# Moving the low-half split of the convolved activations to the Pool engine, and evacuating the first gate tiles of the recurrent layer's output gate early on the Vector engine

A Trainium2 kernel in raw Bass, reviewed for correctness before it was run.

## The reference

~~~python
import math, functools
import jax, jax.numpy as jnp
from jax import lax
import numpy as np
D_MODEL = 1024
BATCH = 1
SEQ = 512
DEPTH = 2
DEC_BATCH = 8
DEC_SEQ = 1
PAST_LEN = 256
PAGE_SIZE = 128
N_EVEN = (DEPTH + 1) // 2
N_ODD = DEPTH // 2
H_A = 4
DK_A = 64
DV_A = 2 * DK_A
Q_BLOCK = 128
H_B = 4
DK_B = 64
DV_B = 128
MLSTM_CHUNK = 128
GATE_CAP = 15.0
D_RNN = 1280
N_BLK = 5
BW = D_RNN // N_BLK
CONV_W = 4
LRU_C = 8.0
D_FF = -(-8 * D_MODEL // (3 * 256)) * 256
ALPHA = (2.0 * DEPTH) ** 0.25
BETA = (8.0 * DEPTH) ** -0.25
ALIBI_SLOPES = np.array([2.0 ** (-8.0 * (h + 1) / H_A) for h in range(H_A)], np.float32)
EVEN_SIZES = [H_A * 2 * DK_A, H_A * 2 * DK_A, H_A * DV_A, H_B * DK_B, H_B * DK_B, H_B * DV_B, H_B * DV_B, H_B, H_B]
EVEN_SPLITS = np.cumsum(EVEN_SIZES)[:-1].tolist()
P_EVEN = sum(EVEN_SIZES)
D_MIX_EVEN = H_A * DV_A + H_B * DV_B
kernel_name = "hybrid_diffattn_mlstm_rglru_decoder_step"
def layer_norm(x, g, b, eps=1e-5):
    xf = x.astype(jnp.float32)
    mu = xf.mean(-1, keepdims=True)
    var = jnp.square(xf - mu).mean(-1, keepdims=True)
    return ((xf - mu) * lax.rsqrt(var + eps) * g + b).astype(x.dtype)
def rms_norm(x, g, eps=1e-5):
    xf = x.astype(jnp.float32)
    return (xf * lax.rsqrt(jnp.mean(xf * xf, -1, keepdims=True) + eps) * g).astype(x.dtype)
def diff_attn_prompt(q, k, v, lam):
    bsz, t_len = q.shape[:2]
    n_qb = t_len // Q_BLOCK
    qf = q.astype(jnp.float32) * (DK_A ** -0.5)
    kf = k.astype(jnp.float32)
    vf = v.astype(jnp.float32)
    q_blocks = qf.reshape(bsz, n_qb, Q_BLOCK, H_A, 2, DK_A).transpose(1, 0, 2, 3, 4, 5)
    k_pos = jnp.arange(t_len)
    slopes = jnp.asarray(ALIBI_SLOPES)[:, None, None, None]
    def one_block(args):
        q_blk, blk = args
        q_pos = blk * Q_BLOCK + jnp.arange(Q_BLOCK)
        dist = q_pos[:, None] - k_pos[None, :]
        s = jnp.einsum('bqhjd,bshjd->bhjqs', q_blk, kf)
        s = s - slopes * dist.astype(jnp.float32)
        s = jnp.where(dist >= 0, s, -jnp.inf)
        p = jax.nn.softmax(s, axis=-1)
        w = p[:, :, 0] - lam * p[:, :, 1]
        return jnp.einsum('bhqs,bshv->bqhv', w, vf)
    out = lax.map(one_block, (q_blocks, jnp.arange(n_qb)))
    return out.transpose(1, 0, 2, 3, 4).reshape(bsz, t_len, H_A, DV_A)
def diff_attn_sample(q, k_new, v_new, lam, k_past, v_past):
    past = k_past.shape[1]
    t_len = q.shape[1]
    qf = q.astype(jnp.float32) * (DK_A ** -0.5)
    slopes = jnp.asarray(ALIBI_SLOPES)[:, None, None, None]
    q_pos = past + jnp.arange(t_len)
    dist_past = (q_pos[:, None] - jnp.arange(past)[None, :]).astype(jnp.float32)
    dist_new = q_pos[:, None] - q_pos[None, :]
    s_past = jnp.einsum('bthjd,bshjd->bhjts', qf, k_past.astype(jnp.float32)) - slopes * dist_past
    s_new = jnp.einsum('bthjd,bshjd->bhjts', qf, k_new.astype(jnp.float32)) - slopes * dist_new.astype(jnp.float32)
    s_new = jnp.where(dist_new >= 0, s_new, -jnp.inf)
    p = jax.nn.softmax(jnp.concatenate([s_past, s_new], axis=-1), axis=-1)
    w = p[:, :, 0] - lam * p[:, :, 1]
    return (jnp.einsum('bhts,bshv->bthv', w[..., :past], v_past.astype(jnp.float32))
            + jnp.einsum('bhts,bshv->bthv', w[..., past:], v_new.astype(jnp.float32)))
def mlstm_chunk(carry, xs):
    c_prev, n_prev, m_prev = carry
    q, k, v, ig, lf = xs
    length = q.shape[2]
    b = jnp.cumsum(lf, axis=-1)
    causal = jnp.tril(jnp.ones((length, length), bool))
    d = jnp.where(causal, b[..., :, None] - b[..., None, :] + ig[..., None, :], -jnp.inf)
    inter = b + m_prev[..., None]
    m_t = jnp.maximum(inter, d.max(-1))
    w = jnp.exp(d - m_t[..., None])
    g_inter = jnp.exp(inter - m_t)
    s = jnp.einsum('bhtk,bhsk->bhts', q, k) * w
    num = jnp.einsum('bhts,bhsv->bhtv', s, v) + g_inter[..., None] * jnp.einsum('bhtk,bhvk->bhtv', q, c_prev)
    den = s.sum(-1) + g_inter * jnp.einsum('bhtk,bhk->bht', q, n_prev)
    h = num / jnp.maximum(jnp.abs(den), jnp.exp(-m_t))[..., None]
    g_tot = b[..., -1]
    dl = g_tot[..., None] - b + ig
    m_new = jnp.maximum(g_tot + m_prev, dl.max(-1))
    wl = jnp.exp(dl - m_new[..., None])
    decay = jnp.exp(g_tot + m_prev - m_new)
    c_new = decay[..., None, None] * c_prev + jnp.einsum('bhs,bhsv,bhsk->bhvk', wl, v, k)
    n_new = decay[..., None] * n_prev + jnp.einsum('bhs,bhsk->bhk', wl, k)
    return (c_new, n_new, m_new), h
def mlstm_sequence(q, k, v, ig, lf, c0, n0, m0, chunk):
    bsz, t_len = q.shape[:2]
    n_chunks = t_len // chunk
    def to_chunks(t):
        t = t.reshape((bsz, n_chunks, chunk) + t.shape[2:])
        return jnp.swapaxes(jnp.moveaxis(t, 1, 0), 2, 3)
    init = (c0.astype(jnp.float32), n0.astype(jnp.float32), m0.astype(jnp.float32))
    xs = (to_chunks(q), to_chunks(k), to_chunks(v), to_chunks(ig), to_chunks(lf))
    final, hs = lax.scan(mlstm_chunk, init, xs)
    hs = jnp.moveaxis(jnp.swapaxes(hs, 2, 3), 0, 1).reshape(bsz, t_len, H_B, DV_B)
    return hs, final
def causal_conv(x_ext, w, b):
    t_len = x_ext.shape[1] - (CONV_W - 1)
    y = b
    for j in range(CONV_W):
        y = y + w[j] * x_ext[:, j:j + t_len]
    return y
def linear_scan(a, b, h0):
    def combine(left, right):
        return left[0] * right[0], right[0] * left[1] + right[1]
    a_cum, b_cum = lax.associative_scan(combine, (a, b), axis=1)
    return a_cum * h0[:, None] + b_cum
def setup_inputs(seed: int = 0) -> dict:
    key = jax.random.key(seed)
    ks = iter(jax.random.split(key, 48))
    def nrm(shape, scale=1.0):
        return scale * jax.random.normal(next(ks), shape, jnp.float32)
    n_pages = PAST_LEN // PAGE_SIZE
    n_used = DEC_BATCH * n_pages
    n_pool = n_used + n_used // 4
    perm = jax.random.permutation(next(ks), n_pool)
    page_table = perm[:n_used].reshape(DEC_BATCH, n_pages).astype(jnp.int32)
    u_lru = jax.random.uniform(next(ks), (N_ODD, D_RNN), jnp.float32, 0.9, 0.999)
    a0 = u_lru ** (1.0 / LRU_C)
    lru_lambda = jnp.log(a0) - jnp.log1p(-a0)
    return {
        "x_prompt": nrm((BATCH, SEQ, D_MODEL)),
        "x_sample": nrm((DEC_BATCH, DEC_SEQ, D_MODEL)),
        "cache_k": nrm((N_EVEN, n_pool, PAGE_SIZE, H_A, 2, DK_A)),
        "cache_v": nrm((N_EVEN, n_pool, PAGE_SIZE, H_A, DV_A)),
        "state_C": nrm((N_EVEN, DEC_BATCH, H_B, DV_B, DK_B)),
        "state_n": nrm((N_EVEN, DEC_BATCH, H_B, DK_B)),
        "state_m": nrm((N_EVEN, DEC_BATCH, H_B)),
        "state_h": nrm((N_ODD, DEC_BATCH, D_RNN), 0.5),
        "state_conv": nrm((N_ODD, DEC_BATCH, CONV_W - 1, D_RNN)),
        "page_table": page_table,
        "c_prompt": nrm((BATCH, D_MODEL)),
        "c_sample": nrm((DEC_BATCH, D_MODEL)),
        "w_ada": nrm((DEPTH, D_MODEL, 6 * D_MODEL), 0.5 * D_MODEL ** -0.5),
        "b_ada": nrm((DEPTH, 6 * D_MODEL), 0.01),
        "ln_g": 1.0 + nrm((DEPTH, 2, D_MODEL), 0.01),
        "ln_b": nrm((DEPTH, 2, D_MODEL), 0.01),
        "w_in_even": nrm((N_EVEN, D_MODEL, P_EVEN), D_MODEL ** -0.5),
        "w_out_even": nrm((N_EVEN, D_MIX_EVEN, D_MODEL), BETA * D_MIX_EVEN ** -0.5),
        "lam": nrm((N_EVEN, 4, DK_A), 0.1),
        "attn_norm_g": 1.0 + nrm((N_EVEN, DV_A), 0.01),
        "mlstm_norm_g": 1.0 + nrm((N_EVEN, H_B, DV_B), 0.01),
        "b_i": nrm((N_EVEN, H_B), 0.1),
        "b_f": jax.random.uniform(next(ks), (N_EVEN, H_B), jnp.float32, 3.0, 6.0),
        "w_in_odd": nrm((N_ODD, D_MODEL, 2 * D_RNN), D_MODEL ** -0.5),
        "w_out_odd": nrm((N_ODD, D_RNN, D_MODEL), BETA * D_RNN ** -0.5),
        "conv_w": nrm((N_ODD, CONV_W, D_RNN), CONV_W ** -0.5),
        "conv_b": nrm((N_ODD, D_RNN), 0.01),
        "w_a": nrm((N_ODD, N_BLK, BW, BW), BW ** -0.5),
        "b_a": nrm((N_ODD, D_RNN), 0.01),
        "w_x": nrm((N_ODD, N_BLK, BW, BW), BW ** -0.5),
        "b_x": nrm((N_ODD, D_RNN), 0.01),
        "lru_lambda": lru_lambda,
        "w_ffn_in": nrm((DEPTH, D_MODEL, 2 * D_FF), D_MODEL ** -0.5),
        "w_ffn_out": nrm((DEPTH, D_FF, D_MODEL), BETA * D_FF ** -0.5),
    }
def reference(x_prompt, x_sample, cache_k, cache_v, state_C, state_n, state_m, state_h, state_conv, page_table,
              c_prompt, c_sample, w_ada, b_ada, ln_g, ln_b, w_in_even, w_out_even, lam, attn_norm_g, mlstm_norm_g,
              b_i, b_f, w_in_odd, w_out_odd, conv_w, conv_b, w_a, b_a, w_x, b_x, lru_lambda, w_ffn_in, w_ffn_out):
    f32 = jnp.float32
    def modulations(c, li):
        mod = jax.nn.silu(c) @ w_ada[li] + b_ada[li]
        return jnp.split(mod[:, None, :], 6, axis=-1)
    def post_norm(x, sub, gate, li, j):
        return layer_norm(ALPHA * x + (1.0 + gate) * sub, ln_g[li, j], ln_b[li, j])
    def even_mixer(u, li, attend, c0, n0, m0, chunk):
        e = li // 2
        bsz, t_len, _ = u.shape
        aq, ak, av, bq, bk, bv, bo, bi, bf = jnp.split(u @ w_in_even[e], EVEN_SPLITS, axis=-1)
        aq = aq.reshape(bsz, t_len, H_A, 2, DK_A)
        ak = ak.reshape(bsz, t_len, H_A, 2, DK_A)
        av = av.reshape(bsz, t_len, H_A, DV_A)
        lam_init = 0.8 - 0.6 * math.exp(-0.3 * li)
        lp = lam[e].astype(f32)
        lam_val = jnp.exp(jnp.sum(lp[0] * lp[1])) - jnp.exp(jnp.sum(lp[2] * lp[3])) + lam_init
        a_out = attend(aq, ak, av, lam_val)
        a_out = rms_norm(a_out, attn_norm_g[e]) * (1.0 - lam_init)
        q = bq.reshape(bsz, t_len, H_B, DK_B).astype(f32) * (DK_B ** -0.5)
        k = bk.reshape(bsz, t_len, H_B, DK_B).astype(f32)
        v = bv.reshape(bsz, t_len, H_B, DV_B).astype(f32)
        ig = GATE_CAP * jnp.tanh((bi + b_i[e]).astype(f32) / GATE_CAP)
        lf = jax.nn.log_sigmoid((bf + b_f[e]).astype(f32))
        h, (c_n, n_n, m_n) = mlstm_sequence(q, k, v, ig, lf, c0, n0, m0, chunk)
        h = rms_norm(h, mlstm_norm_g[e]) * jax.nn.sigmoid(bo.astype(f32)).reshape(bsz, t_len, H_B, DV_B)
        mixed = jnp.concatenate([a_out.reshape(bsz, t_len, -1), h.reshape(bsz, t_len, -1)], axis=-1).astype(u.dtype)
        return mixed @ w_out_even[e], ak, av, c_n, n_n, m_n
    def odd_mixer(u, li, h0, conv0):
        o = li // 2
        bsz, t_len, _ = u.shape
        g, xr = jnp.split(u @ w_in_odd[o], 2, axis=-1)
        x_ext = jnp.concatenate([conv0.astype(xr.dtype), xr], axis=1)
        xc = causal_conv(x_ext, conv_w[o], conv_b[o]).astype(f32)
        xb = xc.reshape(bsz, t_len, N_BLK, BW)
        r = jax.nn.sigmoid(jnp.einsum('btnc,ncd->btnd', xb, w_a[o].astype(f32)).reshape(bsz, t_len, D_RNN) + b_a[o])
        i = jax.nn.sigmoid(jnp.einsum('btnc,ncd->btnd', xb, w_x[o].astype(f32)).reshape(bsz, t_len, D_RNN) + b_x[o])
        log_a = -LRU_C * r * jax.nn.softplus(-lru_lambda[o].astype(f32))
        a = jnp.exp(log_a)
        b = jnp.sqrt(-jnp.expm1(2.0 * log_a)) * (i * xc)
        h = linear_scan(a, b, h0.astype(f32))
        y = (h.astype(u.dtype) * jax.nn.gelu(g)) @ w_out_odd[o]
        return y, h[:, -1], x_ext[:, -(CONV_W - 1):]
    def ffn(u, li):
        gate, up = jnp.split(u @ w_ffn_in[li], 2, axis=-1)
        return (jax.nn.silu(gate) * up) @ w_ffn_out[li]
    xp, xs = x_prompt, x_sample
    bp, bs = xp.shape[0], xs.shape[0]
    k_p, v_p, k_s, v_s = [], [], [], []
    cp_l, np_l, mp_l, cs_l, ns_l, ms_l = [], [], [], [], [], []
    hp_l, convp_l, hs_l, convs_l = [], [], [], []
    for li in range(DEPTH):
        mod_p = modulations(c_prompt, li)
        mod_s = modulations(c_sample, li)
        up = xp * (1.0 + mod_p[1]) + mod_p[0]
        us = xs * (1.0 + mod_s[1]) + mod_s[0]
        if li % 2 == 0:
            e = li // 2
            yp, akp, avp, c_n, n_n, m_n = even_mixer(
                up, li, diff_attn_prompt,
                jnp.zeros((bp, H_B, DV_B, DK_B), f32), jnp.zeros((bp, H_B, DK_B), f32), jnp.zeros((bp, H_B), f32),
                MLSTM_CHUNK)
            k_p.append(akp.reshape(bp, -1, PAGE_SIZE, H_A, 2, DK_A))
            v_p.append(avp.reshape(bp, -1, PAGE_SIZE, H_A, DV_A))
            cp_l.append(c_n); np_l.append(n_n); mp_l.append(m_n)
            k_past = cache_k[e, page_table].reshape(bs, -1, H_A, 2, DK_A)
            v_past = cache_v[e, page_table].reshape(bs, -1, H_A, DV_A)
            attend_s = functools.partial(diff_attn_sample, k_past=k_past, v_past=v_past)
            ys, aks, avs, c_n, n_n, m_n = even_mixer(us, li, attend_s, state_C[e], state_n[e], state_m[e], xs.shape[1])
            k_s.append(aks); v_s.append(avs)
            cs_l.append(c_n); ns_l.append(n_n); ms_l.append(m_n)
        else:
            o = li // 2
            yp, h_n, conv_n = odd_mixer(up, li, jnp.zeros((bp, D_RNN), f32), jnp.zeros((bp, CONV_W - 1, D_RNN), xp.dtype))
            hp_l.append(h_n); convp_l.append(conv_n)
            ys, h_n, conv_n = odd_mixer(us, li, state_h[o], state_conv[o])
            hs_l.append(h_n); convs_l.append(conv_n)
        xp = post_norm(xp, yp, mod_p[2], li, 0)
        xs = post_norm(xs, ys, mod_s[2], li, 0)
        up = xp * (1.0 + mod_p[4]) + mod_p[3]
        us = xs * (1.0 + mod_s[4]) + mod_s[3]
        xp = post_norm(xp, ffn(up, li), mod_p[5], li, 1)
        xs = post_norm(xs, ffn(us, li), mod_s[5], li, 1)
    k_prompt = jnp.stack(k_p)
    v_prompt = jnp.stack(v_p)
    k_sample = jnp.stack(k_s)
    v_sample = jnp.stack(v_s)
    C_prompt, n_prompt, m_prompt = jnp.stack(cp_l), jnp.stack(np_l), jnp.stack(mp_l)
    C_sample, n_sample, m_sample = jnp.stack(cs_l), jnp.stack(ns_l), jnp.stack(ms_l)
    h_prompt, conv_prompt = jnp.stack(hp_l), jnp.stack(convp_l)
    h_sample, conv_sample = jnp.stack(hs_l), jnp.stack(convs_l)
    return (xp, xs, k_prompt, v_prompt, k_sample, v_sample, C_prompt, n_prompt, m_prompt,
            C_sample, n_sample, m_sample, h_prompt, conv_prompt, h_sample, conv_sample)
_drawn_inputs = setup_inputs
def setup_inputs(seed=0):
    import zlib
    import numpy as np
    out = dict(_drawn_inputs(seed))
    spreads = {}
    factors = {'ln_g': 2.728,
     'lam': 2.701,
     'attn_norm_g': 32.105,
     'mlstm_norm_g': 64.0,
     'b_a': 52.602,
     'b_x': 23.423,
     'ln_b': 4.361,
     'conv_b': 8.0}
    for name, (base, spread) in spreads.items():
        noise = np.random.default_rng([zlib.crc32(name.encode()), seed]).standard_normal(out[name].shape)
        drawn = base * np.exp(spread * noise) if base else spread * noise
        out[name] = __import__('jax').numpy.asarray(drawn.astype(out[name].dtype))
    for name, factor in factors.items():
        out[name] = (out[name] * factor).astype(out[name].dtype)
    return out
~~~

## The kernel before

This version passed the check below.

Parts that the change does not touch are left out, as marked.

~~~python
from contextlib import ExitStack
import math
import numpy as np
import concourse.bass as bass
from concourse import mybir
F32 = mybir.dt.float32
F32R = mybir.dt.float32r
I32 = mybir.dt.int32
ACT = mybir.ActivationFunctionType
ALU = mybir.AluOpType
AX = mybir.AxisListType
P = 128
D = 1024
KD = D // P
SEQ = 512
NS = 8
HALF = 256
HS = NS // 2
HT = HALF + HS
H = 4
DK = 64
DV = 128
DR = 1280
KR = DR // P
DFF = 2816
KF = DFF // P
KH = KF // 2
PAGE = 128
NPG = 2
NPOOL = 20
E_COLS = 3072
ALPHA = 4.0 ** 0.25
LAM_INIT = 0.2
BIG = 1e30
EPS = 1e-5
NRAW, NSPLIT, NGRP = 4, 2, 4
SLOT = 2048
STEPS, ADA_EARLY = 18, 6
C_ID, C_MASK, C_DIST, C_SEL, C_COMB, C_SLOPE, C_DROW, C_ADA = 0, 128, 640, 1152, 2176, 2240, 2241, 2498
C_SELV = 2507
C_END = 2571
# ... lines 42 to 64 left out
def plan():
# ... lines 66 to 71 left out
    def stage(name, n, k, m, uses):
        s = Stage(name, n, k, m, uses)
        s.c0, s.g0 = stage.c, one.g
        stage.c += n
        one.g += n * uses
# ... lines 77 to 137 left out
def trunk(nc, a, o):
    st, use, order = plan()
    def mod_use(s, c):
        return use[("mod", c)] if s.name == "ada1" else s.g0 + (2 * c - 1 if c else 0)
    def sel_use(s, c):
        if s.name == "ada1":
            return use[("sel", c)]
        return s.g0 + (2 * c + 2 if c < s.n - 1 else 2 * c + 1)
    chunk_stage = {}
    for s in order:
# ... lines 148 to 150 left out
    def chunk_last_use(c):
        s = chunk_stage[c]
        if s.name[:3] == "ada":
            return mod_use(s, c - s.c0)
        return s.g0 + (c - s.c0 + 1) * s.uses - 1
    def chunk_floats(c):
        s = chunk_stage[c]
        return s.k * s.m
    with ExitStack() as ctx:
        def sb(name, shape, dt=F32):
            return ctx.enter_context(nc.sbuf_tensor(name, shape, dt))
        def sem(name):
            return ctx.enter_context(nc.semaphore(name))
# ... lines 164 to 173 left out
        OT = sb("OT", [P, KR, 40])
        sp8 = sb("sp8", [P, 4, KR])
        bT = sb("bT", [P, 101])
        gA = sb("gA", [P, 1])
# ... lines 178 to 184 left out
        psig = sb("psig", [P, 1])
        xrS = sb("xrS", [P, KR, NS])
        pgt = sb("pgt", [P, 16], I32)
        mpv = sb("mpv", [P, H])
# ... lines 189 to 191 left out
        HTB = 2 * HT * 4
        cH = nc.alloc_sbuf_tensor_at("cH", [P, KD, 18], F32R, offset=base)
        OS = nc.alloc_sbuf_tensor_at("OS", [P, KR, 20], F32, offset=base)
        base += KR * 20 * 4
        smp = nc.alloc_sbuf_tensor_at("smp", [P, 20, NS], F32, offset=base)
        tS = nc.alloc_sbuf_tensor_at("tS", [P, 2, KR, NS], F32, offset=base)
        base += 20 * NS * 4
        def at(name, shape, off, dt=F32):
            return nc.alloc_sbuf_tensor_at(name, shape, dt, offset=base + off)
        O_U = 24 * HTB
        O_L = 40 * HTB
# ... lines 203 to 208 left out
        UH, UL = at("UH", [P, KD, 2, HT], O_U, F32R), at("UL", [P, KD, 2, HT], O_U + 8 * HTB, F32R)
        xtok = at("xtok", [P, 4, D], 0)
        RA, CR = at("RA", [P, D], 16384), at("CR", [P, D], 20480)
        RO = at("RO", [P, DR], 24576)
        BR, NR = at("BR", [P, P], 29696), at("NR", [P, P], 30208)
        lamr = at("lamr", [P, 272], 43 * HTB)
        proj = at("proj", [P, 24, 2, HT], 0)
        O_M = O_U
# ... lines 217 to 237 left out
        PT = [PTall[:, pt_off[i]:pt_off[i] + 512 - i * P] for i in range(4)]
# ... lines 239 to 256 left out
        O_S = 49664
        Sc = am("Sc", [P, NPG, 64], O_S)
        Pq = am("Pq", [P, 257], O_S + 512)
        s8 = am("s8", [P, 64], O_S + 1568)
        CqS = am("CqS", [P, NS, H], O_S + 1824)
        wTs = am("wTs", [P, 3, 32], O_S + 1952)
        pks = am("pks", [P, NS, 16], O_S + 2336)
        Comb = am("Comb", [P, 32], O_S + 2848)
        sm8 = am("sm8", [P, 96], O_S + 2976)
        np8 = am("np8", [P, 512], O_S + 3360)
        t32 = am("t32", [P, 2, 32], O_S + 5408)
        cfac = am("cfac", [P, 2, 32], O_S + 5664)
        rsS = am("rsS", [P, 8, 2, HS], O_S + 5920)
        MH, ML = at("MH", [P, 8, 2, HT], O_U, F32R), at("ML", [P, 8, 2, HT], O_U + 8 * HTB, F32R)
        rrh, rrl = at("rrh", [P, 2, HT], 6 * HTB, F32R), at("rrl", [P, 2, HT], 7 * HTB, F32R)
        mxb = [at(f"mxb{i}", [P, 2, HT], (8 + i) * HTB) for i in range(2)]
        HH, HL = at("HH", [P, KH, 2, HT], 0, F32R), at("HL", [P, KH, 2, HT], 11 * HTB, F32R)
        silb = [at(f"silb{i}", [P, 2, HT], O_L + (5 + i) * HTB) for i in range(2)]
        hb = [at(f"hb{i}", [P, 2, HT], O_L + (7 + i) * HTB) for i in range(2)]
        xr = at("xr", [P, KR, 2 * HT], 0)
        rT, qT = at("rT", [P, KR, 2, HT], 0), at("qT", [P, KR, 2, HT], 0)
        YH = at("YH", [P, KR, 2, HT], 0, F32R)
        xc = at("xc", [P, KR, 2, HT], 10 * HTB)
        XL, YL = at("XL", [P, KR, 2, HT], 10 * HTB, F32R), at("YL", [P, KR, 2, HT], 10 * HTB, F32R)
        isb = [at(f"isb{i}", [P, 2, HT], (20 + i) * HTB) for i in range(2)]
        asq = [at(f"asq{i}", [P, 2, HT], (22 + i) * HTB) for i in range(2)]
        OST = at("OST", [P, DR], 20 * HTB)
        XH, aT = at("XH", [P, KR, 2, HT], 40 * HTB, F32R), at("aT", [P, KR, 2, HT], 40 * HTB)
        gb = [at(f"gb{i}", [P, 2, HT], (50 + i) * HTB) for i in range(2)]
        ytok = [at(f"ytok{i}", [P, D], i * 4096) for i in range(4)]
        ysamp = at("ysamp", [P, D], 16384)
        xsm = at("xsm", [P, KD, NS], 20480)
        psum = [ctx.enter_context(nc.psum_tensor(f"ps{i}", [P, 2, 512], F32)) for i in range(NGRP)]
        raw_loaded = [sem(f"raw_loaded{i}") for i in range(NRAW)]
        hi_done, lo_done = sem("hi_done"), sem("lo_done")
        filled = sem("psum_filled")
        freed = [sem(f"psum_freed{i}") for i in range(NGRP)]
        consts_loaded, x_loaded, small_loaded = sem("consts_loaded"), sem("x_loaded"), sem("small_loaded")
        memset_done = sem("memset_done")
        silu_c, c_hi, c_lo = sem("silu_c"), sem("c_hi"), sem("c_lo")
        dve_step, act_step, pool_step = sem("dve_step"), sem("act_step"), sem("pool_step")
        d_ready, n_ready, u_ready = sem("d_ready"), sem("n_ready"), sem("u_ready")
        uhi_ready, ulo_ready, x_ready = sem("uhi_ready"), sem("ulo_ready"), sem("x_ready")
        z_ready, sq_ready, acc_step = sem("z_ready"), sem("sq_ready"), sem("acc_step")
        mu_ready, var_ready, sd_ready = sem("mu_ready"), sem("var_ready"), sem("sd_ready")
        sil_ready, h_ready, hhi_ready, hlo_ready = sem("sil_ready"), sem("h_ready"), sem("hhi_ready"), sem("hlo_ready")
        evac = sem("proj_evacuated")
        act_q, dve_q = sem("act_answer"), sem("dve_ask")
        exq, pxq = sem("score_arg_ready"), sem("score_exp_ready")
        pt_ready, cm_ready = sem("pt_ready"), sem("cm_ready")
        for_pe = sem("dve_for_pe")
        pb_ready, w_ready = sem("p_ready"), sem("w_ready")
        smax_ready = sem("smax_ready")
        past_k = [sem(f"past_k{i}") for i in range(2)]
        past_v = [sem(f"past_v{i}") for i in range(NS)]
        k_used = sem("past_k_used")
        tok_hi, tok_lo, kq_ready, cq_ready = sem("tokens_hi"), sem("tokens_lo"), sem("kq_ready"), sem("cq_ready")
        rr_hi, tokens_stored = sem("rr_hi"), sem("tokens_stored")
        state_loaded, region_q = sem("state_loaded"), sem("region_free")
        state_n_loaded = sem("state_n_loaded")
        region_p = sem("prompt_states_stored")
        for_store = sem("dve_for_store")
        stored = sem("stored")
        rm_sq, rm_sd, rm_in, mix_hi, mix_lo = sem("rms_sq"), sem("rms_sd"), sem("rms_in"), sem("mix_hi"), sem("mix_lo")
        mx_ready = sem("mixed_ready")
        cv0, cv_ready, xch, xcl = sem("conv_first"), sem("conv_ready"), sem("xc_hi"), sem("xc_lo")
        hs_ready = sem("h_states_ready")
        i_ready, ix_ready, a_ready, q_ready, sqrt_ready = sem("i_ready"), sem("ix_ready"), sem("a_ready"), sem("q_ready"), sem("sqrt_ready")
        y_ready, yhi_ready, ylo_ready = sem("y_ready"), sem("yhi_ready"), sem("ylo_ready")
        y_stored, c_loaded, rsq_used, rr_ready = sem("y_stored"), sem("c_loaded"), sem("rsq_used"), sem("rr_ready")
        out_ready = sem("out_ready")
        zero_ready = sem("history_zero")
        block = ctx.enter_context(nc.Block())
        def ps(g):
            return psum[g % NGRP]
        def wait_filled(eng, g):
            eng.wait_ge(filled, g + 1)
        def free(ins, g):
            ins.then_inc(freed[g % NGRP], 1)
        def chain(eng, s):
            n = [0]
            def link(ins):
                n[0] += 1
                ins.then_inc(s, 1)
                eng.wait_ge(s, n[0])
            return link
        landed = {}
        def settled(eng, s, n=1):
            landed[s] = landed.get(s, 0) + n
            eng.wait_ge(s, landed[s])
        def tok(t):
            return t[:, :, 0:HALF]
        def smpl(t):
            return t[:, :, HALF:HT]
        def pT(g):
            return ps(g)[:, :, 0:HT]
        def weight_view(s):
# ... lines 354 to 399 left out
        N_SMALL = 15
# ... lines 401 to 460 left out
        def _(pool):
# ... lines 462 to 548 left out
                        settled(pool, acc_step)
                    else:
                        pool.wait_ge(acc_step, k)
                        pool.tensor_tensor(accS[:], accS[:], xT[:, t], ALU.add).then_inc(acc_step, 1)
                        settled(pool, acc_step)
                    pool.wait_ge(sq_ready, 8 * r + t + 1)
                    if t == 0:
                        pool.tensor_copy(accQ[:], sqb[t % 2][:]).then_inc(acc_step, 1)
                        settled(pool, acc_step)
                    else:
                        pool.tensor_tensor(accQ[:], accQ[:], sqb[t % 2][:], ALU.add).then_inc(acc_step, 1)
                        settled(pool, acc_step)
            def ln_center(r):
                pool.wait_ge(mu_ready, r + 1)
                for t in range(KD):
                    if t >= 2:
                        pool.wait_ge(n_ready, 8 * r + t - 1)
                    pool.tensor_tensor(db[t % 2][:], xT[:, t], mu[:], ALU.subtract).then_inc(d_ready, 1)
                    settled(pool, d_ready)
            for r in range(4):
                ln_sums(r)
                ln_center(r)
                if r == 1:
                    pool.wait_ge(ulo_ready, 8 * 3)
                    pool.memset(xr[:, :, 0:3], 0.0).then_inc(zero_ready, 1)
                    settled(pool, zero_ready)
                    s = st["wax"]
                    for t in range(KR):
                        g = s.g0 + 2 * (t - t % 2) + 3
                        wait_filled(pool, g)
                        link(pool.tensor_tensor(xc[:, t], XH[:, t].bitcast(F32), XL[:, t].bitcast(F32), ALU.add))
                        pool.wait_ge(freed[(g - 1 + t % 2) % NGRP], (g - 1 + t % 2) // NGRP + 1)
                        pool.tensor_tensor(xc[:, t], xc[:, t], isb[t % 2][:], ALU.mult).then_inc(ix_ready, 1)
                        settled(pool, ix_ready)
                    s = st["oing"]
                    for t in range(KR):
                        pool.wait_ge(hs_ready, t + 1)
                        pool.wait_ge(freed[(s.g0 + t) % NGRP], (s.g0 + t) // NGRP + 1)
                        pool.tensor_tensor(xc[:, t], xc[:, t], gb[t % 2][:], ALU.mult).then_inc(y_ready, 1)
                        settled(pool, y_ready)
                    pool.wait_ge(out_ready, 2)
                    store(o["conv_prompt"][0, 0], OST[0:3])
                    store(o["conv_sample"][0][:, 2, :], OST[3:11])
                    store(o["h_prompt"][0], OST[11:12])
                    store(o["h_sample"][0], OST[12:20])
                    count["rows_stored"] = stores[0]
            pool.wait_ge(stored, 16 * stores[0])
        def middle_act(act, link, hi):
            act.wait_ge(evac, 24)
            nc.scalar.activation(proj[:, 20:24], proj[:, 20:24], ACT.Sigmoid).then_inc(act_q, 1)
            settled(act, act_q)
            act.wait_ge(act_q, 4)
            g = use_gate
            wait_filled(act, g)
            act.wait_ge(dve_q, 3)
            nc.scalar.activation(rows[0:4, 0], ps(g)[0:4, :, 0:HT], ACT.Tanh, scale=1.0 / 15.0,
                                 bias=sml[0:4, 8:9]).then_inc(act_q, 1)
            settled(act, act_q)
            act.wait_ge(dve_q, 4)
            nc.scalar.activation(rows[0:4, 2], rows[0:4, 2], ACT.Exp, scale=-1.0).then_inc(act_q, 1)
            settled(act, act_q)
            act.wait_ge(act_q, 6)
            nc.scalar.activation(rows[0:4, 2], rows[0:4, 2], ACT.Ln, bias=1.0).then_inc(act_q, 1)
            settled(act, act_q)
            ada = st["ada1"]
# ... lines 614 to 732 left out
        def cm_sem(ins):
            ins.then_inc(cm_ready, 1)
            settled(nc.scalar, cm_ready)
        use_gate = st["gate"].g0
        @block.scalar
        def _(act):
# ... lines 739 to 796 left out
            def ffn(l):
                for hf in range(2):
                    s = st[f"fi{l}{hf}"]
                    for c in range(s.n):
                        k = (2 * l + hf) * KH + c
                        g = s.g0 + 2 * c
                        wait_filled(act, g)
                        if k >= 2:
                            act.wait_ge(h_ready, k - 1)
                        ins = nc.scalar.activation(silb[c % 2][:], pT(g), ACT.Silu)
                        free(ins, g)
                        act.wait_ge(freed[g % NGRP], g // NGRP + 1)
# ... lines 809 to 849 left out
            def high_xc(t):
                act.wait_ge(cv_ready, t + 1)
                nc.scalar.activation(XH[:, t], xc[:, t], ACT.Identity).then_inc(xch, 1)
                settled(act, xch)
            s = st["oinx"]
            for c in range(s.n):
                hi(s.c0 + c + 2)
                for m in range(2):
                    t = 2 * c + m
                    g = s.g0 + t
                    wait_filled(act, g)
                    if t == 0:
                        act.wait_ge(zero_ready, 1)
                    nc.scalar.activation(xr[:, t, 3:3 + SEQ].rearrange("p (a b) -> p a b", a=2), ps(g)[:, :, 0:HALF], ACT.Identity)
                    nc.scalar.activation(xc[:, t], pT(g), ACT.Identity, scale=OT[:, t, 35:36],
                                         bias=OT[:, t, 36:37]).then_inc(cv0, 1)
                    settled(act, cv0)
                    if t >= 1:
                        high_xc(t - 1)
            high_xc(KR - 1)
            s = st["wax"]
            for b in range(s.n):
                for m in range(2):
                    t, g = 2 * b + m, s.g0 + 4 * b + m
                    wait_filled(act, g)
                    if t == 0:
                        act.wait_ge(for_store, 8)
                    free(nc.scalar.activation(rT[:, t], pT(g), ACT.Sigmoid, bias=OT[:, t, 37:38]), g)
                    act.wait_ge(freed[g % NGRP], g // NGRP + 1)
                for m in range(2):
                    t, g = 2 * b + m, s.g0 + 4 * b + 2 + m
                    wait_filled(act, g)
                    if t >= 2:
                        act.wait_ge(ix_ready, t - 1)
                    free(nc.scalar.activation(isb[m][:], pT(g), ACT.Sigmoid, bias=OT[:, t, 38:39]), g)
                    act.wait_ge(freed[g % NGRP], g // NGRP + 1)
                hi(s.c0 + b + 2)
            s = st["oing"]
            for t in range(KR):
                act.wait_ge(ix_ready, t + 1)
                link(nc.scalar.activation(aT[:, t], rT[:, t], ACT.Exp, scale=sp8[:, 3, t:t + 1]))
                nc.scalar.activation(qT[:, t], rT[:, t], ACT.Tanh, scale=sp8[:, 2, t:t + 1])
                if t >= 2:
                    act.wait_ge(q_ready, t - 1)
                nc.scalar.activation(asq[t % 2][:], aT[:, t], ACT.Square).then_inc(a_ready, 1)
                settled(act, a_ready)
                if t == 5:
                    hi(s.c0 + 2)
            for t in range(KR):
                act.wait_ge(q_ready, t + 1)
                nc.scalar.activation(qT[:, t], qT[:, t], ACT.Sqrt).then_inc(sqrt_ready, 1)
                settled(act, sqrt_ready)
            def high_y(t):
                act.wait_ge(y_ready, t + 1)
                nc.scalar.activation(YH[:, t], xc[:, t], ACT.Identity).then_inc(yhi_ready, 1)
                settled(act, yhi_ready)
            hi(s.c0 + 3)
            for t in range(KR):
                if t >= 4 and t % 2 == 0:
                    hi(s.c0 + t // 2 + 2)
                g = s.g0 + t
                wait_filled(act, g)
                if t >= 2:
                    act.wait_ge(y_ready, t - 1)
                free(nc.scalar.activation(gb[t % 2][:], pT(g), ACT.Gelu_apprx_tanh), g)
                act.wait_ge(freed[g % NGRP], g // NGRP + 1)
                if t >= 1:
                    high_y(t - 1)
            high_y(KR - 1)
            s = st["oout"]
            for c in range(s.n):
                if c >= 1:
                    squares(2, c - 1)
                hi(s.c0 + c + 2)
            squares(2, KD - 1)
            ln_sqrt(2)
            split_u(3)
            ffn(1)
            split_u(4)
        def middle_dve(dve, link, lo, modulation_rows, select, modulation_sums):
            v = nc.vector
            v.tensor_copy(smp[:, 0:20].rearrange("p t (a b) -> p t a b", a=2), proj[:, 0:20, :, HALF:HT]).then_inc(for_pe, 1)
            settled(dve, for_pe)
            v.tensor_scalar(sml[0:4, 8:9], bgi[0:4, 0:1], 1.0 / 15.0, None, ALU.mult).then_inc(dve_q, 1)
            settled(dve, dve_q)
            g = use_gate
            wait_filled(dve, g)
            x_f = rows[0:4, 1]
            link(v.tensor_scalar(x_f, ps(g)[32:36, :, 0:HT], bgi[32:36, 1:2], None, ALU.add))
            link(v.tensor_scalar(rows[0:4, 2], x_f, -1.0, None, ALU.mult))
            v.tensor_tensor(rows[0:4, 2], rows[0:4, 2], x_f, ALU.max).then_inc(dve_q, 1)
            settled(dve, dve_q)
# ... lines 942 to 945 left out
            dve.wait_ge(freed[g % NGRP], g // NGRP + 1)
            link(v.tensor_tensor(x_f, x_f, rows[0:4, 2], ALU.subtract))
            one_row = ones[0:4, 0:1].broadcast_to([4, HALF])
            for hf in range(2):
                ini = 0.0 if hf == 0 else rows[0:4, 3, 0, HALF - 1:HALF]
                link(v.tensor_tensor_scan(rows[0:4, 3, hf, 0:HALF], one_row, x_f[:, hf, 0:HALF], ini, ALU.mult, ALU.add))
            link(v.tensor_tensor(tok(rows[0:4, 4]), tok(rows[0:4, 0]), tok(rows[0:4, 3]), ALU.subtract))
            for hf in range(2):
                ini = 0.0 if hf == 0 else rowc[0:4, 0, HALF - 1:HALF]
# ... lines 955 to 1078 left out
            v.tensor_tensor(stoks[0:NS, 1].rearrange("p (a c) -> p a c", a=2),
                            stok[0:NS].rearrange("p (a c) -> p a c", c=512)[:, 0:4:3],
                            stoks[0:NS, 0].bitcast(F32).rearrange("p (a c) -> p a c", a=2), ALU.subtract).then_inc(tok_lo, 1)
            settled(dve, tok_lo)
            for b in range(NS):
# ... lines 1084 to 1108 left out
            link(v.tensor_tensor(sm8[0:NS, 0:4], sm8[0:NS, 4:8], ig, ALU.max))
            link(v.tensor_tensor(sm8[0:NS, 16:20], ig, sm8[0:NS, 0:4], ALU.subtract))
            v.tensor_tensor(sm8[0:NS, 20:24], sm8[0:NS, 4:8], sm8[0:NS, 0:4], ALU.subtract).then_inc(dve_q, 1)
            settled(dve, dve_q)
            q_, k_ = stok[0:NS, 1536:1792], stok[0:NS, 1792:2048]
# ... lines 1114 to 1195 left out
            dve.wait_ge(rr_hi, 1)
            v.tensor_tensor(rrl[0:8], rmb[1][0:8], rrh[0:8].bitcast(F32), ALU.subtract).then_inc(rr_ready, 1)
            settled(dve, rr_ready)
            def low_mixed(t):
                dve.wait_ge(mix_hi, t + 1)
                v.tensor_tensor(ML[:, t], mxb[t % 2][:], MH[:, t].bitcast(F32), ALU.subtract).then_inc(mix_lo, 1)
                settled(dve, mix_lo)
            for t in range(8):
# ... lines 1204 to 1206 left out
                gain = gA[:, 0:1] if t < 4 else bT[:, 97 + t - 4:98 + t - 4]
                free(v.scalar_tensor_tensor(mxb[t % 2][:], src, gain, pT(g), ALU.mult, ALU.mult), g)
                dve.wait_ge(freed[g % NGRP], g // NGRP + 1)
                if t >= 4:
# ... lines 1211 to 1216 left out
        def _(dve):
            link = chain(dve, dve_step)
            v = nc.vector
            def lo(c):
# ... lines 1221 to 1224 left out
                if s.name == "gate":
                    src = raw[c % NRAW][:, 0:64].rearrange("p (k g m) -> p k g m", k=8, g=2)
                    vh = whi[c % 2][:, 0:1024].rearrange("p (k g m) -> p k g m", k=8, m=32)[:, :, 0:2, 0:4]
                    vl = wlo[c % 2][:, 0:1024].rearrange("p (k g m) -> p k g m", k=8, m=32)[:, :, 0:2, 0:4]
                    ins = v.tensor_tensor(vl, src, vh.bitcast(F32), ALU.subtract)
                else:
                    f = chunk_floats(c)
                    ins = v.tensor_tensor(wlo[c % 2][:, 0:f], raw[c % NRAW][:, 0:f], whi[c % 2][:, 0:f].bitcast(F32),
                                          ALU.subtract)
                ins.then_inc(lo_done, 1)
                settled(dve, lo_done)
# ... lines 1236 to 1238 left out
            link(v.tensor_tensor(cH[:, :, 9:18], ps(g)[:, 0, 0:72].rearrange("p (k c) -> p k c", c=9),
                                 cH[:, :, 0:9].bitcast(F32), ALU.subtract))
            free(v.tensor_copy(sml[0:1, 0:1], ps(g)[0:1, 0, 0:1]), g)
            dve.wait_ge(freed[g % NGRP], g // NGRP + 1)
# ... lines 1243 to 1273 left out
            def decay_and_lambda():
# ... lines 1275 to 1288 left out
                link(v.tensor_scalar(sp8[:, 3], sp8[:, 0], -8.0, None, ALU.mult))
                link(v.tensor_tensor(lamr[0:1, 260:261], lamr[0:1, 259:260], lamr[0:1, 258:259], ALU.subtract))
                v.tensor_scalar(neglr[0:1], lamr[0:1, 260:261], -LAM_INIT, None, ALU.add).then_inc(for_pe, 1)
                settled(dve, for_pe)
# ... lines 1293 to 1328 left out
            def make_u(q):
                r = q - 1
                def low(t):
                    dve.wait_ge(uhi_ready, 8 * q + t + 1)
                    v.tensor_tensor(UL[:, t], ub[t % 2][:], UH[:, t].bitcast(F32), ALU.subtract).then_inc(ulo_ready, 1)
                    settled(dve, ulo_ready)
                for t in range(KD):
# ... lines 1336 to 1371 left out
            def ln_stats(r, c):
                g = use[("lnm", r)]
                wait_filled(dve, g)
                free(v.tensor_copy(mu[:], pT(g)), g)
                dve.wait_ge(freed[g % NGRP], g // NGRP + 1)
                dve.wait_ge(freed[g % NGRP], g // NGRP + 1)
# ... lines 1378 to 1381 left out
                wait_filled(dve, g)
                free(v.tensor_tensor(tv[:], pT(g), tv[:], ALU.subtract), g)
                dve.wait_ge(freed[g % NGRP], g // NGRP + 1)
                dve.wait_ge(freed[g % NGRP], g // NGRP + 1)
# ... lines 1386 to 1391 left out
            def ffn(l):
                for hf in range(2):
                    s = st[f"fi{l}{hf}"]
                    for c in range(s.n):
                        k = (2 * l + hf) * KH + c
                        g = s.g0 + 2 * c + 1
                        wait_filled(dve, g)
                        dve.wait_ge(freed[(g - 1) % NGRP], (g - 1) // NGRP + 1)
                        v.tensor_tensor(hb[c % 2][:], pT(g), silb[c % 2][:], ALU.mult).then_inc(h_ready, 1)
                        settled(dve, h_ready)
                        dve.wait_ge(h_ready, k + 1)
# ... lines 1403 to 1406 left out
                        dve.wait_ge(hhi_ready, k + 1)
                        v.tensor_tensor(HL[:, c], hb[c % 2][:], HH[:, c].bitcast(F32), ALU.subtract).then_inc(hlo_ready, 1)
                        settled(dve, hlo_ready)
                    lo(s.c0 + s.n + 1)
                    s = st[f"fo{l}{hf}"]
                    for c in range(s.n):
                        residual(2 * l + 1, c, s.g0 + c, hf == 1)
                        if hf == 0 or c < s.n - 1:
                            lo(s.c0 + c + 2)
# ... lines 1416 to 1419 left out
            for c in range(s.n):
                for m in range(2):
                    t, g = 2 * c + m, s.g0 + 2 * c + m
                    wait_filled(dve, g)
                    scale = 0.125 if t < 4 or 12 <= t < 14 else 1.0
                    free(v.tensor_scalar(proj[:, t], pT(g), scale, None, ALU.mult), g)
                    dve.wait_ge(freed[g % NGRP], g // NGRP + 1)
                dve.wait_ge(freed[g % NGRP], g // NGRP + 1)
                v.memset(sml[:, 5:6], 0.0).then_inc(evac, 2)
                settled(dve, evac, 2)
                lo(s.c0 + c + 2)
            lo(st["gate"].c0 + 2)
            g = use["lam"]
            wait_filled(dve, g)
            free(v.tensor_copy(neglam[:], ps(g)[:, 0, 0:1]), g)
            dve.wait_ge(freed[g % NGRP], g // NGRP + 1)
            middle_dve(dve, link, lo, modulation_rows, select, modulation_sums)
            s = st["eout"]
            for c in range(s.n):
                for m in range(2):
                    residual(0, 2 * c + m, s.g0 + 2 * c + m, True)
                if c < s.n - 1:
                    lo(s.c0 + c + 2)
            ln_stats(0, s.c0 + s.n + 1)
            make_u(1)
            ffn(0)
            make_u(2)
            def per_tile(col, n=NS):
                return OT[:, :, col:col + 1].broadcast_to([P, KR, n])
            link(v.tensor_tensor(tS[:, 0], OT[:, :, 0:24:3], per_tile(32), ALU.mult))
            for j in range(1, 3):
                link(v.tensor_tensor(tS[:, 1], OT[:, :, j:24:3], per_tile(32 + j), ALU.mult))
                link(v.tensor_tensor(tS[:, 0], tS[:, 0], tS[:, 1], ALU.add))
            def low_xc(t):
                dve.wait_ge(xch, t + 1)
                v.tensor_tensor(XL[:, t], xc[:, t], XH[:, t].bitcast(F32), ALU.subtract).then_inc(xcl, 1)
                settled(dve, xcl)
            s = st["oinx"]
            for c in range(s.n):
                for m in range(2):
                    t = 2 * c + m
                    g = s.g0 + t
                    if t >= 1:
                        low_xc(t - 1)
                    dve.wait_ge(cv0, t + 1)
                    free(v.tensor_copy(xrS[:, t].rearrange("p (a b) -> p a b", a=2), ps(g)[:, :, HALF:HT]), g)
                    dve.wait_ge(freed[g % NGRP], g // NGRP + 1)
                    link(v.tensor_tensor(smpl(xc[:, t]), smpl(xc[:, t]), tS[:, 0, t].rearrange("p (a b) -> p a b", a=2), ALU.add))
                    for j in range(3):
                        ins = v.scalar_tensor_tensor(tok(xc[:, t]), xr[:, t, j:j + SEQ].rearrange("p (a b) -> p a b", a=2),
                                                     OT[:, t, 32 + j:33 + j], tok(xc[:, t]), ALU.mult, ALU.add)
                        if j < 2:
                            link(ins)
                    ins.then_inc(cv_ready, 1)
                    settled(dve, cv_ready)
                lo(s.c0 + c + 2)
            low_xc(KR - 1)
            link(v.tensor_copy(OS[:, :, 0:3], xr[:, :, SEQ:SEQ + 3]))
            v.tensor_copy(OS[:, :, 3:11], xrS[:]).then_inc(for_store, 1)
            settled(dve, for_store)
            for b in range(st["wax"].n):
                lo(st["wax"].c0 + b + 2)
            s = st["oing"]
            for t in range(KR):
                dve.wait_ge(a_ready, t + 1)
                v.scalar_tensor_tensor(qT[:, t], asq[t % 2][:], 1.0, qT[:, t], ALU.add, ALU.mult).then_inc(q_ready, 1)
                settled(dve, q_ready)
                if t == 5:
                    lo(s.c0 + 2)
            for t in range(KR):
                dve.wait_ge(sqrt_ready, t + 1)
                link(v.tensor_tensor(qT[:, t], qT[:, t], xc[:, t], ALU.mult))
                link(v.tensor_tensor(stmp[:], smpl(aT[:, t]), OT[:, t, 24:32].rearrange("p (a b) -> p a b", a=2), ALU.mult))
                link(v.tensor_tensor_scan(xc[:, t, 0, 0:HALF], aT[:, t, 0, 0:HALF], qT[:, t, 0, 0:HALF], 0.0, ALU.mult, ALU.add))
                link(v.tensor_tensor_scan(xc[:, t, 1, 0:HALF], aT[:, t, 1, 0:HALF], qT[:, t, 1, 0:HALF],
                                          xc[:, t, 0, HALF - 1:HALF], ALU.mult, ALU.add))
                link(v.tensor_tensor(smpl(xc[:, t]), stmp[:], smpl(qT[:, t]), ALU.add))
                link(v.tensor_copy(OS[:, t, 11:12], xc[:, t, 1, HALF - 1:HALF]))
                v.tensor_copy(OS[:, t, 12:20].rearrange("p (a b) -> p a b", a=2), smpl(xc[:, t])).then_inc(hs_ready, 1)
                settled(dve, hs_ready)
                if t in (1, 5, 8):
                    lo(s.c0 + {1: 3, 5: 4, 8: 5}[t])
            for t in range(KR):
                if t == 7:
                    lo(s.c0 + 6)
                dve.wait_ge(yhi_ready, t + 1)
                v.tensor_tensor(YL[:, t], xc[:, t], YH[:, t].bitcast(F32), ALU.subtract).then_inc(ylo_ready, 1)
                settled(dve, ylo_ready)
            for i, key in enumerate(("osA", "osB")):
                g = use[key]
                wait_filled(dve, g)
                n = 1024 if i == 0 else 256
                ins = v.tensor_copy(OST[0:20, i * 1024:i * 1024 + n], ps(g)[0:20].rearrange("p a b -> p (a b)")[:, 0:n])
                free(ins, g)
# ... lines 1514 to 1518 left out
            for c in range(s.n):
                residual(2, c, s.g0 + c, True)
                if c < s.n - 1:
                    lo(s.c0 + c + 2)
# ... lines 1523 to 1541 left out
        def middle_pe(pe, begin, done, mod_products, mod_select):
            T = nc.tensor
# ... lines 1544 to 1742 left out
        def _(pe):
            T = nc.tensor
# ... lines 1745 to 1749 left out
            def products(s, c, xh, xl, it=None):
# ... lines 1751 to 1754 left out
                for m in range(s.uses):
                    g = s.g0 + c * s.uses + m
                    begin(g, it, s.uses * NRAW // NGRP)
                    for k in range(s.k):
# ... lines 1759 to 1764 left out
            def gemm(name, xh, xl, ready, n_ready):
                s = st[name]
                slot = s.c0 % 2
                for m in range(s.uses):
                    begin(s.g0 + m)
                pe.wait_ge(lo_done, s.c0 + 1)
                for k in range(s.k):
                    pe.wait_ge(ready, n_ready + k + 1)
                    for m in range(s.uses):
                        g = s.g0 + m
                        wc = slice(k * s.m + m * P, k * s.m + (m + 1) * P)
                        for w, x in ((whi, xh), (whi, xl), (wlo, xh)):
# ... lines 1777 to 1802 left out
            def setup_pe():
# ... lines 1804 to 1814 left out
                begin(use["to"])
                done(rows_to_cols(use["to"], RO, 40, KR))
            def mod_products(s, c, it=None):
                gc = s.c0 + c
# ... lines 1819 to 1874 left out
            for b in range(s.n):
                gc = s.c0 + b
                pe.wait_ge(lo_done, gc + 1)
                pe.wait_ge(xcl, 2 * b + 2)
                for r in range(4):
                    g = s.g0 + 4 * b + r
                    begin(g)
                    for k in range(2):
                        w0 = (r // 2) * 512 + k * 256 + (r % 2) * P
                        wc = slice(w0, w0 + P)
                        for wt, x in ((whi, XH), (whi, XL), (wlo, XH)):
                            for hf in range(2):
                                ins = T.matmul(ps(g)[:, hf, 0:HT], wt[gc % 2][:, wc], x[:, 2 * b + k, hf],
                                               start=(k == 0 and wt is whi and x is XH), stop=(k == 1 and wt is wlo))
                    done(ins)
            for c in range(st["oing"].n):
                products(st["oing"], c, UH, UL)
            pe.wait_ge(hs_ready, KR)
            for i, key in enumerate(("osA", "osB")):
                g = use[key]
# ... lines 1895 to 1917 left out
_OUTS = [
# ... lines 1919 to 1925 left out
def kernel(**inputs):
# ... lines 1927 to 1930 left out
    for name, value in list(inputs.items()) + [("consts", constants())]:
        arr = np.ascontiguousarray(value)
        arrays[f"in_{name}"] = arr
        ins[name] = nc.dram_tensor(f"in_{name}", arr.shape, mybir.dt.from_np(arr.dtype), kind="ExternalInput").ap()
    outs = {n: nc.dram_tensor(f"out_{n}", shape, F32, kind="ExternalOutput").ap() for n, shape in _OUTS}
# ... lines 1936 to 1939 left out
~~~

## The change

The recurrent layer's convolution loop is relieved on the Vector engine by letting Pool, idle there, form `XL = xc - XH`. In the gate projection, the Vector engine copies the first four PSUM groups raw into SBUF during the `q` loop, so the Tensor engine can go on to later chunks before ScalarE reaches its Gelu loop. ScalarE then applies Gelu in place to those four tiles. Two of them borrow the `isb` buffers, which are free once the input-gate products are done.

~~~diff
--- before.py
+++ after.py
@@ -282,8 +282,11 @@
         asq = [at(f"asq{i}", [P, 2, HT], (22 + i) * HTB) for i in range(2)]
         OST = at("OST", [P, DR], 20 * HTB)
         XH, aT = at("XH", [P, KR, 2, HT], 40 * HTB, F32R), at("aT", [P, KR, 2, HT], 40 * HTB)
         gb = [at(f"gb{i}", [P, 2, HT], (50 + i) * HTB) for i in range(2)]
+        NG_RAW = 4
+        def gate_buf(t):
+            return isb[t - 2] if t in (2, 3) else gb[t % 2]
         ytok = [at(f"ytok{i}", [P, D], i * 4096) for i in range(4)]
         ysamp = at("ysamp", [P, D], 16384)
         xsm = at("xsm", [P, KD, NS], 20480)
         psum = [ctx.enter_context(nc.psum_tensor(f"ps{i}", [P, 2, 512], F32)) for i in range(NGRP)]
@@ -319,9 +322,9 @@
         stored = sem("stored")
         rm_sq, rm_sd, rm_in, mix_hi, mix_lo = sem("rms_sq"), sem("rms_sd"), sem("rms_in"), sem("mix_hi"), sem("mix_lo")
         mx_ready = sem("mixed_ready")
         cv0, cv_ready, xch, xcl = sem("conv_first"), sem("conv_ready"), sem("xc_hi"), sem("xc_lo")
-        hs_ready = sem("h_states_ready")
+        hs_ready, gelu_ready = sem("h_states_ready"), sem("gelu_ready")
         i_ready, ix_ready, a_ready, q_ready, sqrt_ready = sem("i_ready"), sem("ix_ready"), sem("a_ready"), sem("q_ready"), sem("sqrt_ready")
         y_ready, yhi_ready, ylo_ready = sem("y_ready"), sem("yhi_ready"), sem("ylo_ready")
         y_stored, c_loaded, rsq_used, rr_ready = sem("y_stored"), sem("c_loaded"), sem("rsq_used"), sem("rr_ready")
         out_ready = sem("out_ready")
@@ -571,8 +574,12 @@
                 if r == 1:
                     pool.wait_ge(ulo_ready, 8 * 3)
                     pool.memset(xr[:, :, 0:3], 0.0).then_inc(zero_ready, 1)
                     settled(pool, zero_ready)
+                    for t in range(KR):
+                        pool.wait_ge(xch, t + 1)
+                        pool.tensor_tensor(XL[:, t], xc[:, t], XH[:, t].bitcast(F32), ALU.subtract).then_inc(xcl, 1)
+                        settled(pool, xcl)
                     s = st["wax"]
                     for t in range(KR):
                         g = s.g0 + 2 * (t - t % 2) + 3
                         wait_filled(pool, g)
@@ -582,10 +589,13 @@
                         settled(pool, ix_ready)
                     s = st["oing"]
                     for t in range(KR):
                         pool.wait_ge(hs_ready, t + 1)
-                        pool.wait_ge(freed[(s.g0 + t) % NGRP], (s.g0 + t) // NGRP + 1)
-                        pool.tensor_tensor(xc[:, t], xc[:, t], gb[t % 2][:], ALU.mult).then_inc(y_ready, 1)
+                        if t < NG_RAW:
+                            pool.wait_ge(gelu_ready, t + 1)
+                        else:
+                            pool.wait_ge(freed[(s.g0 + t) % NGRP], (s.g0 + t) // NGRP + 1)
+                        pool.tensor_tensor(xc[:, t], xc[:, t], gate_buf(t)[:], ALU.mult).then_inc(y_ready, 1)
                         settled(pool, y_ready)
                     pool.wait_ge(out_ready, 2)
                     store(o["conv_prompt"][0, 0], OST[0:3])
                     store(o["conv_sample"][0][:, 2, :], OST[3:11])
@@ -907,13 +917,18 @@
             for t in range(KR):
                 if t >= 4 and t % 2 == 0:
                     hi(s.c0 + t // 2 + 2)
                 g = s.g0 + t
-                wait_filled(act, g)
-                if t >= 2:
-                    act.wait_ge(y_ready, t - 1)
-                free(nc.scalar.activation(gb[t % 2][:], pT(g), ACT.Gelu_apprx_tanh), g)
-                act.wait_ge(freed[g % NGRP], g // NGRP + 1)
+                b = gate_buf(t)
+                if t < NG_RAW:
+                    act.wait_ge(freed[g % NGRP], g // NGRP + 1)
+                    nc.scalar.activation(b[:], b[:], ACT.Gelu_apprx_tanh).then_inc(gelu_ready, 1)
+                    settled(act, gelu_ready)
+                else:
+                    wait_filled(act, g)
+                    act.wait_ge(y_ready, t - 3 if t < 6 else t - 1)
+                    free(nc.scalar.activation(b[:], pT(g), ACT.Gelu_apprx_tanh), g)
+                    act.wait_ge(freed[g % NGRP], g // NGRP + 1)
                 if t >= 1:
                     high_y(t - 1)
             high_y(KR - 1)
             s = st["oout"]
@@ -1449,19 +1464,13 @@
             link(v.tensor_tensor(tS[:, 0], OT[:, :, 0:24:3], per_tile(32), ALU.mult))
             for j in range(1, 3):
                 link(v.tensor_tensor(tS[:, 1], OT[:, :, j:24:3], per_tile(32 + j), ALU.mult))
                 link(v.tensor_tensor(tS[:, 0], tS[:, 0], tS[:, 1], ALU.add))
-            def low_xc(t):
-                dve.wait_ge(xch, t + 1)
-                v.tensor_tensor(XL[:, t], xc[:, t], XH[:, t].bitcast(F32), ALU.subtract).then_inc(xcl, 1)
-                settled(dve, xcl)
             s = st["oinx"]
             for c in range(s.n):
                 for m in range(2):
                     t = 2 * c + m
                     g = s.g0 + t
-                    if t >= 1:
-                        low_xc(t - 1)
                     dve.wait_ge(cv0, t + 1)
                     free(v.tensor_copy(xrS[:, t].rearrange("p (a b) -> p a b", a=2), ps(g)[:, :, HALF:HT]), g)
                     dve.wait_ge(freed[g % NGRP], g // NGRP + 1)
                     link(v.tensor_tensor(smpl(xc[:, t]), smpl(xc[:, t]), tS[:, 0, t].rearrange("p (a b) -> p a b", a=2), ALU.add))
@@ -1472,9 +1481,8 @@
                             link(ins)
                     ins.then_inc(cv_ready, 1)
                     settled(dve, cv_ready)
                 lo(s.c0 + c + 2)
-            low_xc(KR - 1)
             link(v.tensor_copy(OS[:, :, 0:3], xr[:, :, SEQ:SEQ + 3]))
             v.tensor_copy(OS[:, :, 3:11], xrS[:]).then_inc(for_store, 1)
             settled(dve, for_store)
             for b in range(st["wax"].n):
@@ -1483,8 +1491,16 @@
             for t in range(KR):
                 dve.wait_ge(a_ready, t + 1)
                 v.scalar_tensor_tensor(qT[:, t], asq[t % 2][:], 1.0, qT[:, t], ALU.add, ALU.mult).then_inc(q_ready, 1)
                 settled(dve, q_ready)
+                if t in (0, 2, 5, 7):
+                    tg = (0, 2, 5, 7).index(t)
+                    g = s.g0 + tg
+                    wait_filled(dve, g)
+                    if tg == 2:
+                        dve.wait_ge(ix_ready, KR)
+                    free(v.tensor_copy(gate_buf(tg)[:], pT(g)), g)
+                    dve.wait_ge(freed[g % NGRP], g // NGRP + 1)
                 if t == 5:
                     lo(s.c0 + 2)
             for t in range(KR):
                 dve.wait_ge(sqrt_ready, t + 1)
~~~

## The check

The check is the build for the chip, then a run in the instruction-level simulator with its race detector on. The run must end, and the outputs must be finite and agree with the reference within bounds. The ways it can end:

A. it passes
B. a data race: two accesses to the same memory (SBUF, PSUM or DRAM) that nothing orders, a PSUM bank conflict among them
C. a semaphore race: a wait that different increments can meet, or an increment or clear that is not ordered with a wait and can change what the wait sees
D. deadlock or hang: instructions wait on each other for ever, whether the build finds the cycle, the simulator stops, or the run times out
E. NaN or inf turns up in an output or on the way
F. wrong values: finite, but they differ from the reference by more than the check allows
G. a read of memory that was never written or still holds another tile's data, or an access out of bounds
H. the build refuses the kernel: no space, an operand or instruction that the hardware rules do not allow, or a check of the builder such as low-precision accumulation
I. the chip stops the program with an error

## The review, before the run

Sizes used: `KR` = 10, `NGRP` = 4, `wax` has 20 uses and `oing` has 10. Write G for `st["oing"].g0`.

**1. `XL` on Pool, in place over `xc` (both at 10*HTB).**
- The chain for tile t is DVE `cv_ready`, then ACT `high_xc` and `xch`, then Pool `pool.wait_ge(xch, t + 1)`, then `xcl`. This covers the DVE writes of `xc[t]`, ACT's read of it and ACT's write of `XH[t]`.
- PE still waits `xcl` at 2b+2, and ten increments meet the largest wait of 10.
- Pool later reads `XL` in `xc = XH + XL` behind `settled(pool, xcl)` and behind `wait_filled`, so PE has finished with it.
- DVE no longer waits on `xch`. Its next access to `xc` comes after `sqrt_ready`, which ACT issues only after observing `ix_ready`.
- No cycle: Pool enters the loop after `zero_ready`, and neither ACT nor DVE waits on Pool again inside `oinx`.
- Operands are SBUF only, as Pool requires (the Trainium skill, "PSUM — Partial Sum Buffer").

**2. `gb` written earlier, by DVE at t = 0 and 2.**
- Its range is 50–52 HTB. The visible tensors live then are `rT`/`qT` 0–10, `xc` 10–20, `isb`/`asq` 20–24, `UH`/`UL` 24–40 and `aT` 40–50, with no overlap.
- Older layer-norm buffers that might share the range were finished before `zero_ready`, which reaches DVE through `cv0`.

**3. `isb` as gate buffers 2 and 3.**
- The last Pool reads of `isb` end at `ix_ready` 10, and DVE waits `dve.wait_ge(ix_ready, KR)` before the first copy. The `tg` = 3 copy follows in program order.
- `OST` overlaps 20–22.46 HTB. DVE writes it only after the `YL` loop has seen `yhi_ready` 10, hence `y_ready` 10, so Pool's reads of `isb` are over.

**4. Gelu and its consumers.**
- For t < 4, DVE's `free(v.tensor_copy(...), g)` increments `freed` on completion. ACT waits `g // NGRP + 1`, runs Gelu in place and raises `gelu_ready`; Pool waits t+1. Four increments meet a largest wait of 4.
- Reuse of `gb`: t = 4 and 5 overwrite tiles 0 and 1 and wait `y_ready` 1 and 2 (`t - 3`). From t = 6 the previous user is t-2, and the wait is t-1. Both are exact.

**5. `freed` counts.** Each group is still freed once per use. DVE's increment for G+k follows `wait_filled`, which follows PE's acquisition of the previous free. ACT's increment for G+k+4 follows PE's refill. Increments from different engines on one semaphore are therefore ordered.

**6. Deadlock.**
- When DVE reaches the `q` loop, `lo` has run through `oing.c0 + 1`, so PE can fill G to G+3 from groups that ACT freed in `wax`.
- The wait for `ix_ready` 10 at t = 5 needs only PE's `wax` results and ACT's completed `wax` loop.
- `hi`/`lo` of `c0+2` need chunk 0; `c0+3` needs chunk 1.
- `c0+4` needs G+5, which needs frees of G and G+1. `c0+5` needs G+7, which needs frees of G+2 and G+3. DVE has issued all four by then.
- `lo(c0+4)` at hs tile 5 waits for ACT at Gelu tile 4, which needs `y_ready` 3 and so only hs tiles 0–2. `lo(c0+5)` at tile 8 needs `y_ready` 5.

**7. PSUM banks.** Each group owns two banks. Only DVE reads G to G+3; ACT reads from G+4 on after `filled`. No two engines share a bank at once.

**8. Numerics and initialisation.** The PSUM copy is fp32 to fp32 over the full `[P, 2, HT]`, so Gelu sees the same values. The subtraction is unchanged, and any rounding difference in the low half is negligible. No unwritten byte is read.

**Least trusted place:** Pool writing an `F32R` destination in `pool.tensor_tensor(XL[:, t], ...)`. The DVE and ACT forms are known to build, but the shown code has no other Pool write of that dtype. The operation and shape are ordinary, and Pool already subtracts fp32 tiles in `ln_center`. The hidden buffer offsets are the second doubt.

Chances: A 83%, B 5%, C 2%, D 3%, E 1%, F 2%, G 1%, H 3%, I 0%.

Forecast: A

## The result

The version passed the check.

## Which parts matter

Each of these was run through the same check:

- the change without its part at lines 586 to 587 (from `pool.wait_ge(freed[(s.g0 + t) % NGRP], (s.g0 + t) // NGRP + 1)`) of the kernel before: failed with a data race ("RaceCondition: Single-core race (core 0) / WRITE(gb0_159) without proper synchronization with prior op READ(gb0_159) which is Pool instruction #145, but this WRITE is only synchronized with Pool instructions through #144. / Prior Instruction I-1995 :  PL TensorTensor wait:S[psum_freed2]>=86 out=[dt.float32@xc_149_set:[[5200, 128], [1, 520]]] in=[dt.float32@xc_149_set:[[5200, 128], [1, 520]], dt.float32@gb0_159_set:[[520, 128], [1, 520]]] op=AluOpType.mult  update:S[y_ready]++1")
- the change without its part at lines 911 to 1456 (from `wait_filled(act, g)`) of the kernel before: failed with a data race ("PsumBankConflict: PSUM bank conflict (core 0): Activation READ(ps2) and the earlier PE WRITE(ps2) both use PSUM bank 4, partitions 0-31, and nothing orders them: the earlier instruction is PE instruction #7144 and engine Activation is only synchronized with PE instructions through #7097. Two engines may not access one 2048-byte PSUM bank within the same 32-partition quadrant at the same time, reads included and whether or not their bytes overlap (here partitions 0-127 on PE and 0-127 on Activation): the bank is one single-ported RAM per partition and the")

## Why

The riskiest place is the hand-over of the first four gate tiles, whose owner changes twice. DVE copies PSUM to `gate_buf(tg)` and frees the group. ACT applies Gelu in place. Pool multiplies.

**Pool must wait for Gelu.** After the change, `freed` for tiles 0–3 means only that DVE has copied the raw values, so Pool waits `pool.wait_ge(gelu_ready, t + 1)`.
- The run with the old Pool text failed on `gb0` with a data race.
- Its read waits `S[psum_freed2]>=86`. With `g // NGRP + 1` and `g % NGRP` that is group 4·85+2 = 342.
- The message as printed does not name the writing instruction. The counts fit ACT's in-place Gelu of tile 0. ACT has seen `ix_ready` 10, the last Pool instruction before the gate multiplies, which matches "through #144". It has seen nothing of the multiply of tile 0, #145.
- A later ACT write to `gb0` does not fit: by trip 4 ACT has run `high_y(0)` to `high_y(2)` and seen `y_ready` 3.

**ACT must leave PSUM for those tiles.** DVE frees groups G to G+3, where G is `st["oing"].g0`, so PE may refill them. ACT therefore reads SBUF, after `act.wait_ge(freed[g % NGRP], g // NGRP + 1)`.
- The run with the old ACT text failed with a PSUM bank conflict between ACT's read of `ps2` and PE's write.
- A `filled` wait is only a lower bound. It stays met while PE overwrites the group. If group 342 is tile 0, `ps2` is also tile 0's group, which agrees with the first run.

**`isb` as gate buffers 2 and 3.** The line is `dve.wait_ge(ix_ready, KR)` before the `tg` = 2 copy at t = 5.
- Without it, DVE would know only `a_ready` 6. ACT raises that after its `wax` loop has seen `ix_ready` 8 (the wait for `t - 1` at t = 9), which covers tiles 0 to 7. Pool's read of `isb[0]` for tile 8 would therefore be unordered with the copy. This was not run.
- The copy into `isb[1]` at t = 7 follows in DVE's program order.

**`XL` over `xc`.** Pool waits `xch`, which ACT raises after reading `xc[t]` for `XH[t]`. Waiting on `cv_ready` instead would let Pool overwrite bytes that ACT still reads. This was not run. PE's `pe.wait_ge(xcl, 2 * b + 2)` is still met by ten increments, now from Pool.

**No cycle in the DVE loop.**
- In DVE's code the copies at t = 0, 2 and 5 come before `lo(s.c0 + 2)`, and the last copy, at t = 7, after it.
- With two tiles to a chunk, as the `t // 2` spacing suggests, tiles 0–3 need chunks 0 and 1. Those low halves DVE has already made in its `wax` loop (`lo(st["wax"].c0 + b + 2)`).
- A copy of tile 4 placed before `lo(s.c0 + 2)` would make DVE wait for a group that needs its own later instruction. This was not run.

**Numerics.** The copies are fp32 and cover the same extent, so Gelu sees the same inputs.

The evidence does not isolate the `XL` move, the `ix_ready` wait or the DVE copies, since no run leaves them out. The tool text does not name tiles. What else uses the 50–52 HTB range cannot be read in full from the printed code, and for that only the pass speaks.

## On a chip

The pass does not show that the change saves time: the Trainium skill's "GPSIMD Engine Reference" puts two-input elementwise work on GpSimd at about half of VectorE's rate and notes that the two share SBUF interfaces. Whether a chip's Pool engine forms `XL` in its `F32R` destination with the simulator's bits rests on nothing shown.

## The review in hindsight

The forecast of A was right. The deciding step was section 4, which traced DVE's `free`, ACT's `freed` wait, `gelu_ready` and Pool's wait as one chain. Section 7 added "Only DVE reads G to G+3". The two runs with parts left out break those statements: the old Pool text drops the `gelu_ready` wait (and also reads `gb[t % 2]` for tiles 2 and 3), and the old ACT text reads G to G+3 from PSUM and raises no `gelu_ready`.

The counts in sections 3 and 6 used real trip numbers, including "needs `y_ready` 3 and so only hs tiles 0–2", which already takes `high_y` into account.

Section 4 leaves one thing out. The `y_ready` waits it calls "exact" do match the last readers of `gb`, but they are redundant. By trip t, ACT has already run `high_y(t - 2)` and seen `y_ready` t − 1, so at t = 4 the wait for 1 is already met by 3. The step was right; `high_y` already gives the same ordering.

The named least trusted place, Pool's write to an `F32R` tile, is settled for the build and the simulator by the pass.

## What to carry to other kernels

When a buffer's release moves to another engine, re-read every wait on the old semaphore: the count may be unchanged while its meaning has shifted from "result ready" to "raw copy taken". Move the reader and the releaser together, because a "filled" wait that is already met does not stop the producer from refilling a freed PSUM group. For each reuse of a buffer, work out which count the writing engine has really observed and compare it with the last reader's trip.
